# A change to a kernel

A Trainium2 kernel in raw Bass. Each change is traced through the code before it is run; then its result is given, and at the end why.

## The inputs

From the reference program:

~~~python
D_MODEL = 1024
BATCH = 1
SEQ = 1024
DEPTH = 1
D_HEAD = 64
H_SB = 8
H_DSA = 8
H_IDX = 8
D_IDX = 32
SB_W = H_SB * D_HEAD
DSA_W = H_DSA * D_HEAD
IDX_QW = H_IDX * D_IDX
IN_COLS = 3 * SB_W + 3 * DSA_W + IDX_QW + D_IDX + H_IDX + 2 * D_MODEL
D_FF = 4 * D_MODEL
N_META = 16
BLOCK_Q = 128
K_SEL_MAX = 256
ROPE_THETA = 500000.0
RMS_EPS = 1e-6
kernel_name = "hybrid_stickbreak_dsa_gated"
_drawn_inputs = setup_inputs
def setup_inputs(seed: int = 0) -> dict:
    key = jax.random.key(seed)
    ks = jax.random.split(key, 16)
    nrm = lambda k, shape, scale: jax.random.normal(k, shape, jnp.float32) * scale
    return {
        "x": nrm(ks[0], (BATCH, SEQ, D_MODEL), 1.0),
        "meta_tokens": nrm(ks[1], (N_META, D_MODEL), 1.0),
        "w_in": nrm(ks[2], (DEPTH, D_MODEL, IN_COLS), D_MODEL ** -0.5),
        "b_gate": nrm(ks[3], (DEPTH, 2 * D_MODEL), 0.1),
        "w_branch_sb": nrm(ks[4], (DEPTH, SB_W, D_MODEL), SB_W ** -0.5),
        "w_branch_dsa": nrm(ks[5], (DEPTH, DSA_W, D_MODEL), DSA_W ** -0.5),
        "w_out": nrm(ks[6], (DEPTH, D_MODEL, D_MODEL), D_MODEL ** -0.5),
        "g_mix_pre": 1.0 + nrm(ks[7], (DEPTH, D_MODEL), 0.02),
        "g_mix_post": 1.0 + nrm(ks[8], (DEPTH, D_MODEL), 0.02),
        "w_mlp_in": nrm(ks[9], (DEPTH, D_MODEL, D_FF), D_MODEL ** -0.5),
        "w_mlp_out": nrm(ks[10], (DEPTH, D_FF, D_MODEL), D_FF ** -0.5),
        "g_mlp_pre": 1.0 + nrm(ks[11], (DEPTH, D_MODEL), 0.02),
        "g_mlp_post": 1.0 + nrm(ks[12], (DEPTH, D_MODEL), 0.02),
    }
def setup_inputs(seed=0):
    import zlib
    import numpy as np
    out = dict(_drawn_inputs(seed))
    spreads = {}
    factors = {'g_mix_post': 30.502, 'g_mlp_pre': 38.498, 'g_mlp_post': 63.238}
    for name, (base, spread) in spreads.items():
        noise = np.random.default_rng([zlib.crc32(name.encode()), seed]).standard_normal(out[name].shape)
        drawn = base * np.exp(spread * noise) if base else spread * noise
        out[name] = __import__('jax').numpy.asarray(drawn.astype(out[name].dtype))
    for name, factor in factors.items():
        out[name] = (out[name] * factor).astype(out[name].dtype)
    return out
~~~

## The kernel

This version passes the check below. Parts that the changes do not touch are left out, as marked.

~~~python
import itertools
from contextlib import ExitStack
import numpy as np
import concourse.bass as bass
from concourse import mybir
F32, F32R, BF16, I32 = mybir.dt.float32, mybir.dt.float32r, mybir.dt.bfloat16, mybir.dt.int32
ALU, ACT = mybir.AluOpType, mybir.ActivationFunctionType
ds = bass.ds
P = 128
D = 1024
SEQ = 1024
META = 16
T = META + SEQ
KT = D // P
H, DH = 8, 64
HI, DI = 8, 32
DFF = 4 * D
K_SEL = min(256, SEQ // 4)
EPS = 1e-6
NB = SEQ // P
NT = -(-T // P)
LAST = T % P
HALF = 512
# ... lines 24 to 31 left out
FF = DFF // P
# ... lines 33 to 42 left out
HALVES = [(META, META + HALF), (META + HALF, T)]
# ... lines 44 to 56 left out
def even_chunks(keys):
    n = -(-keys // HALF)
# ... lines 59 to 186 left out
SECOND = [(p_, c_) for c_ in range(FF // 8) for p_ in (1, 5, 6, 3, 2, 7, 4)]
N2 = len(SECOND)
IN_X = (1, 6, 7, 4)
CHAIN_PREV = [max([m_ for m_ in range(i_) if (SECOND[m_][0] in IN_X) == (SECOND[i_][0] in IN_X)], default=None) for i_ in range(N2)]
TO_HALF = {1: (0, 0), 2: (0, 0), 6: (0, 1), 3: (0, 1), 4: (1, 0), 5: (1, 1), 7: (1, 1)}
HALF_PREV = [max([m_ for m_ in range(i_) if TO_HALF[SECOND[m_][0]] == TO_HALF[SECOND[i_][0]]], default=None) for i_ in range(N2)]
F_TYPE = {1: 0, 2: 1, 4: 2, 5: 3, 6: 4, 7: 5, 3: 6}
O_W = 16512
O_END = 229312
O_CONST = O_W + 6 * 4096
O_XA = O_CONST + 4608
# ... lines 198 to 201 left out
O_RB = O_BACK + 4 * NB * 1024
# ... lines 203 to 212 left out
def build(nc, x, meta, w_units, b_gate, g_pre, g_post, g_mlp_pre, g_mlp_post, ident, strict, fill,
          rope_i, rope_d, out):
    with ExitStack() as ctx:
        def at(name, shape, dt, off):
            return nc.alloc_sbuf_tensor_at(name, shape, dt, offset=off)
        def sem(name):
            return ctx.enter_context(nc.semaphore(name))
# ... lines 220 to 229 left out
        g_d, o_d = scratch("g_d", 2 * D, SEQ), scratch("o_d", H, 2 * DH, SEQ)
        h1_d = nc.dram_tensor("h1_d", (SEQ, D), F32, kind="Internal").ap()
        w_raw = at("w_raw", [P, 2, KT, P], F32, O_W)
        w_hi = at("w_hi", [P, 2, KT, P], F32R, O_W + 8192)
        w_lo = at("w_lo", [P, 2, KT, P], F32R, O_W + 16384)
# ... lines 235 to 266 left out
        xs = at("xs", [P, NT, D], F32, O_SEL)
        xn = at("xn", [P, 2, D], F32, O_SEL + NT * D * 4)
        g_bc = at("g_bc", [P, D], F32, O_SEL + NT * D * 4 + 8192)
        junk1 = at("junk1", [P, D], F32, O_SEL + NT * D * 4 + 12288)
        with ExitStack() as st:
            tps = [psum(st, f"n_tps{i}", [P, KT, P]) for i in range(2)]
            const_in, id_in, g_in, sq_done, var_done, std_done, r_done = (sem("n_" + n) for n in ("const", "id", "g", "sq", "var", "std", "r"))
# ... lines 274 to 279 left out
            def _(sp):
# ... lines 281 to 287 left out
                sp.dma_start(g_bc[:], g_pre.broadcast_to([P, D])).then_inc(g_in, 16)
# ... lines 289 to 298 left out
            def _(act):
                act.activation(small[:, 30:31], nc.const_aps.tensor(1.0, (P, 1), F32), ACT.Sqrt)
                def first(c):
                    r, s = rows(c), c % 2
                    act.wait_ge(x_in[c], 32 if c == 0 else 16)
                    act.activation(junk1[0:r], xs[0:r, c], ACT.Square, accum_out=small[0:r, s:s + 1]).then_inc(sq_done, 1)
                    act.wait_ge(var_done, c + 1)
                    act.activation(small[0:r, 4 + s:5 + s], small[0:r, 2 + s:3 + s], ACT.Sqrt).then_inc(std_done, 1)
# ... lines 307 to 318 left out
            def _(dve):
                dve.wait_ge(g_in, 16)
                def first(c):
                    r, s = rows(c), c % 2
                    dve.wait_ge(sq_done, c + 1)
                    dve.tensor_scalar(small[0:r, 2 + s:3 + s], small[0:r, s:s + 1], 1.0 / D, EPS, ALU.mult, ALU.add).then_inc(var_done, 1)
                    dve.wait_ge(std_done, c + 1)
                    dve.reciprocal(small[0:r, 6 + s:7 + s], small[0:r, 4 + s:5 + s]).then_inc(r_done, 1)
                    dve.wait_ge(r_done, c + 1)
                    dve.wait_ge(t_done, c - 1) if c >= 2 else None
                    dve.scalar_tensor_tensor(xn[0:r, s], xs[0:r, c], small[0:r, 6 + s:7 + s], g_bc[0:r], ALU.mult, ALU.mult).then_inc(xn_done, 1)
# ... lines 330 to 357 left out
        stage_hi = at("stage_hi", [P, 2, HALF], F32R, O_STAGE)
        stage_lo = at("stage_lo", [P, 2, HALF], F32R, O_STAGE + 4096)
# ... lines 360 to 379 left out
        rp_t1 = at("rp_t1", [P, HALF], F32, O_A + 8 * T)
        rp_t2 = at("rp_t2", [P, HALF], F32, O_A + 8 * T + 2048)
# ... lines 382 to 384 left out
        relu_b = at("relu_b", [P, 4, HALF], F32, O_PT + 4 * T)
        rp_swp = at("rp_swp", [P, HALF], F32, O_PT + 4 * T + 12288)
# ... lines 387 to 392 left out
        with ExitStack() as st:
            bk = [psum(st, f"bk{i}", [P, HALF]) for i in range(8)]
# ... lines 395 to 540 left out
            def _(pool):
# ... lines 542 to 564 left out
                for j in range(NJ // 2 + 1, NJ + 6):
                    for p in range(4):
                        if j == RELOAD[p] + 1:
                            pool.wait_ge(or_in, 64 * (p + 1))
                            pool.tensor_tensor(o_raw[0][:], o_raw[0][:], o_raw[1][:], ALU.add).then_inc(or_sum, 1)
# ... lines 570 to 729 left out
            def _(act):
# ... lines 731 to 780 left out
                def exponent(j):
# ... lines 782 to 787 left out
                    act.activation(a_buf[:, j % 3, 0:keys], n_buf[:, s, 0:keys], ACT.Exp, scale=-1.0, bias=small[:, 16 + s:17 + s],
                                   accum_out=small[:, sum_col(j):sum_col(j) + 1]).then_inc(exp_done, 1)
# ... lines 790 to 865 left out
            def _(dve):
                def rotate(n):
# ... lines 868 to 876 left out
                    dve.tensor_tensor(rp_t1[:, 0:w], pj[b][:, 0:w], rp_cos[:, c0:c1], ALU.mult).then_inc(rope_t1, 1)
                    dve.tensor_tensor(rp_t2[:, 0:w], rp_swp[:, 0:w], rp_sin[:, c0:c1], ALU.mult).then_inc(rope_t2, 1)
                    dve.wait_ge(rope_t1, r + 1)
                    dve.wait_ge(rope_t2, r + 1)
                    dve.tensor_tensor(rp_t1[:, 0:w], rp_t1[:, 0:w], rp_t2[:, 0:w], ALU.add).then_inc(rope_r, 1)
# ... lines 882 to 894 left out
                def accumulate(m):
# ... lines 896 to 899 left out
                    if h == 0:
                        dve.tensor_scalar(dst, relu_b[:, m % 4, 0:c1 - c0], w, None, ALU.mult).then_inc(s_acc, 1)
                    else:
                        dve.wait_ge(s_acc, m - NCH + 1)
                        dve.scalar_tensor_tensor(dst, relu_b[:, m % 4, 0:c1 - c0], w, dst, ALU.mult, ALU.add).then_inc(s_acc, 1)
                def select():
# ... lines 906 to 915 left out
                    for b in range(1, NB):
                        d0 = SOFF[b] + KEYS[b] - P
                        op(dve.tensor_tensor(sc[:, d0:d0 + P], sc[:, d0:d0 + P], fill_f[:], ALU.add))
                        yield 230
                    settle()
                    for j, b in enumerate(range(1, NB)):
                        op(dve.tensor_scalar(counted[:, blk(b)], sc[:, blk(b)], 0.0, None, ALU.is_ge, ALU.add, accum_out=cnt[:, j:j + 1]))
# ... lines 923 to 927 left out
                    op(dve.tensor_scalar(sgn, neg, -2.0, 1.0, ALU.mult, ALU.add))
                    for j, b in enumerate(range(1, NB)):
                        op(dve.tensor_scalar(thr_n[:, j:j + 1], neg[:, j:j + 1], float(KEYS[b] - 2 * K_SEL + 1), float(K_SEL), ALU.mult, ALU.add))
# ... lines 931 to 933 left out
                    for j, b in enumerate(range(1, NB)):
                        op(dve.tensor_scalar(sc[:, blk(b)], sc[:, blk(b)], sgn[:, j:j + 1], None, ALU.mult))
                        yield 150 + 0.6 * KEYS[b]
                    settle()
                    for bit in reversed(range(BITS)):
# ... lines 939 to 941 left out
                        for j, b in enumerate(range(1, NB)):
                            op(dve.tensor_scalar(counted[:, blk(b)], sc[:, blk(b)], cand[:, j:j + 1], None, ALU.is_ge, ALU.add,
                                                 accum_out=cnt[:, j:j + 1]))
# ... lines 945 to 952 left out
                    op(dve.tensor_tensor(thr, cur, sgn, ALU.mult))
                    for j, b in enumerate(range(1, NB)):
                        op(dve.tensor_scalar(sc[:, blk(b)], sc[:, blk(b)], sgn[:, j:j + 1], None, ALU.mult))
                        yield 150 + 0.6 * KEYS[b]
                    settle()
                    for j, b in enumerate(range(1, NB)):
                        op(dve.tensor_scalar(counted[:, blk(b)], sc[:, blk(b)], thr[:, j:j + 1], None, ALU.is_gt, ALU.add,
                                             accum_out=cnt[:, j:j + 1]))
                        yield 150 + 1.04 * KEYS[b]
                    settle()
                    op(dve.tensor_scalar(need, cnt, -1.0, float(K_SEL), ALU.mult, ALU.add))
                    op(dve.memset(mask0, 0.0))
                    yield 300
                    for j, b in enumerate(range(1, NB)):
# ... lines 967 to 972 left out
                        op(dve.tensor_tensor_scan(tmp, tmp, tmp, 0.0, ALU.add, ALU.bypass))
# ... lines 974 to 978 left out
                        op(dve.scalar_tensor_tensor(tmp, sc[:, blk(b)], thr[:, j:j + 1], tmp, ALU.is_equal, ALU.mult))
                        yield 200 + 1.2 * n
                        settle()
                        op(dve.scalar_tensor_tensor(tmp, sc[:, blk(b)], thr[:, j:j + 1], tmp, ALU.is_gt, ALU.add))
                        yield 200 + 1.2 * n
                        settle()
                        op(dve.tensor_scalar(sc[:, blk(b)], tmp, -1.0, -NEG_MASK, ALU.add, ALU.mult))
                        yield 200 + 0.6 * n
                    settle()
                    for b in range(NB):
                        d0 = SOFF[b] + KEYS[b] - P
                        part = sc[:, d0:d0 + P] if b else mask0[:, KEYS[0] - P:KEYS[0]]
                        op(dve.tensor_tensor(part, part, fill_f[:], ALU.add))
                        yield 230
                    settle()
                def stick(j):
# ... lines 995 to 998 left out
                    dve.tensor_tensor_scan(n[:, ::-1], n[:, ::-1], n[:, ::-1], 1.0, ALU.mult, ALU.bypass).then_inc(scan_done, 1)
                    dve.wait_ge(scan_done, j + 1)
                    a = a_buf[:, j % 3, 0:keys]
                    dve.tensor_tensor(a, a, n_buf[:, s, T - keys + 1:T + 1], ALU.mult).then_inc(a_done, 1)
                def logits(j):
# ... lines 1004 to 1010 left out
                    for m, (c0, c1) in enumerate(ZCH[i]):
# ... lines 1012 to 1017 left out
                        dve.tensor_tensor_reduce(n_buf[:, s, c0:c1], bk[2 + z % 2][:, 0:c1 - c0], mask,
                                                 -DH ** -0.5, last, ALU.add, ALU.min, out).then_inc(zd_used, 1)
                        last = out
                def reciprocals(p):
                    dve.wait_ge(exp_done, 16 * (p + 1))
                    dve.reciprocal(small[:, 192 + 16 * p:208 + 16 * p], small[:, 128 + 16 * p:144 + 16 * p]).then_inc(recip, 1)
                def scale_pair(p):
# ... lines 1025 to 1028 left out
                    for half in range(2):
                        n = TPN["r", p, half]
                        src, cols = bk[TP_BANK[n]][:], slice(half * HALF, (half + 1) * HALF)
                        dve.wait_ge(tp_ready, n + 1)
                        if p < 3:
                            dve.tensor_tensor(o_pair[p][:, cols], o_pair[p][:, cols], src, ALU.mult).then_inc(tp_free, 1)
# ... lines 1035 to 1051 left out
                def add_bottom(k):
# ... lines 1053 to 1055 left out
                    dve.tensor_tensor(dst, dst, o_part(k)[DH:P], ALU.add).then_inc(o_free, 1)
# ... lines 1057 to 1106 left out
        f_d = scratch("f_d", FF // 2, 7, P, HALF)
        raw3 = at("raw3", [P, D], F32, O_TOP)
# ... lines 1109 to 1115 left out
        def wide(name, off):
            return at(name, [P, D], F32R, off)
# ... lines 1118 to 1121 left out
        O_SLOTS, O_MH, O_ML = O_XA + 49152, O_RB, O_RB + KT * SEQ * 4
        HT = KT // 2
        gb = at("gb", [P, 2, D], F32, O_SEL)
        rr, nn = at("rr", [P, 2, D], F32, O_BACK), at("nn", [P, 2, D], F32, O_BACK + 8192)
        t2_raw, t3_raw = (at(n, [P, HT, HALF], F32, O_BACK + 16384 + 8192 * i) for i, n in enumerate(("t2_raw", "t3_raw")))
        m_raw = at("m_raw", [P, KT, SEQ], F32, O_ML)
        t_hi = [at(f"t_hi{i}", [P, HT, HALF], F32R, O_XA + 16384 * i) for i in range(3)]
        t_lo = [at(f"t_lo{i}", [P, HT, HALF], F32R, O_XA + 16384 * i + 8192) for i in range(3)]
        junk_m = at("junk_m", [P, D], F32, O_SLOTS + 12288)
        slot_at = [O_SLOTS, O_SLOTS + 4096, O_SLOTS + 8192, O_W + 8192, O_W + 12288, O_SLOTS + 12288]
        s_hi = [at(f"s_hi{r}", [P, HT, P], F32R, o) for r, o in enumerate(slot_at)]
        s_lo = [at(f"s_lo{r}", [P, HT, P], F32R, o + 2048) for r, o in enumerate(slot_at)]
        unit_at = [O_W, O_W + 4096, O_TOP, O_TOP + 4096, O_BACK + 4096, O_BACK + 8192]
        u_raw = [at(f"u_raw{r}", [P, KT, P], F32, o) for r, o in enumerate(unit_at)]
        s13 = [at(f"s13_{x}", [P, HT, P], F32, O_W + 20480 + 2048 * x) for x in range(2)]
        s24 = [at(f"s24_{x}", [P, HT, P], F32, O_SEL + 4096 + 2048 * x) for x in range(2)]
        def pair_of_tiles(name, off):
            return [at(f"{name}{x}", [P, HALF], F32, off + 2048 * x) for x in range(2)]
        c11, c22 = pair_of_tiles("c11_", O_W + 16384), pair_of_tiles("c22_", O_SEL)
        c12, c21 = pair_of_tiles("c12_", O_BACK), pair_of_tiles("c21_", O_BACK + 20480)
        f_s1, f_s2 = pair_of_tiles("f_s1_", O_BACK + 12288), pair_of_tiles("f_s2_", O_BACK + 24576)
        f_s3, f_s4 = pair_of_tiles("f_s3_", O_BACK + 28672), pair_of_tiles("f_s4_", O_BACK + 16384)
        QP = 4
        f_raw = [at(f"f_raw{r}", [P, QP, HALF], F32, O_ML + 16384 * r) for r in range(2)]
        f_hi = [at(f"f_hi{r}", [P, QP, HALF], F32R, O_XA + 16384 * r) for r in range(2)]
        f_lo = [at(f"f_lo{r}", [P, QP, HALF], F32R, O_XA + 16384 * r + 8192) for r in range(2)]
        v_hi = [at(f"v_hi{r}", [P, QP, HALF], F32R, O_MH + 16384 * r) for r in range(2)]
        v_lo = [at(f"v_lo{r}", [P, QP, HALF], F32R, O_MH + 16384 * r + 8192) for r in range(2)]
        b_raw = {n: at(f"b{n}", [P, QP, HALF], F32, o) for n, o in ((11, O_ML + 8192), (12, O_W), (22, O_TOP), (21, O_BACK + 16384))}
# ... lines 1151 to 1156 stand in the diff
        with ExitStack() as st:
            bank = [psum(st, f"bank{i}", [P, 2 * HALF]) for i in range(4)]
            half_bank = [bank[i // 2][:, i % 2 * HALF:(i % 2 + 1) * HALF] for i in range(8)]
            g_in5 = [sem("b_g0"), sem("b_g1")]
            br_done, br_free, add_done, mh_done, ml_done = (sem("b_" + n) for n in ("mm", "free", "add", "mh", "ml"))
            last_out, last_hi = sem("b_last"), sem("b_lhi")
            mix_ps = [bank[i] for i in (0, 1, 2, 0, 1, 2, 0, 1)]
            turn_ps = bank[3][:].rearrange("p (k n) -> p k n", k=KT)
            x_bank, y_bank, z_bank = [[half_bank[4], half_bank[5]], [half_bank[6], half_bank[7]]], half_bank[2:4], half_bank[0:2]
            tile_x, tile_y = [half_bank[i] for i in (4, 5, 0, 1)], [half_bank[i] for i in (2, 3, 6, 7)]
            names = "mix sq var std rec tt res nn turn hhi hlo".split()
            mix_done, sq_sum, var_done, std_done, rec_done, tt_done, res_done, nn_done, turned, hhi, hlo = (sem("t_" + n) for n in names)
            b12_out, t1_part, t1_raw, t1_lo, t2_out, t3_out = (sem("t_" + n) for n in ("b12", "t1p", "t1r", "t1l", "t2r", "t3r"))
            t_rounded, t_rest, t4_raw = (sem("t_" + n) for n in ("trnd", "trest", "t4raw"))
            u_in = [sem(f"m_u{r}") for r in range(RING)]
            w_sum, s_hi_done, s_lo_done, product, copied, added = (sem("m_" + n) for n in ("wsum", "shi", "slo", "prod", "copy", "add"))
            relu_done, squared, f_sum = (sem("m_" + n) for n in ("relu", "sq", "fsum"))
            f_out = [sem(f"m_fout{n}") for n in range(7)]
# ... lines 1175 to 1181 stand in the diff
            block = st.enter_context(nc.Block())
            stat = lambda q, t: small[:, 32 + 8 * q + t:33 + 8 * q + t]
            TSUM_NO = {(p, c): 4 * c + n for c in range(FF // 8) for n, p in enumerate((5, 6, 7, 4))}
            def first_raw(p, j):
                if p == 1:
                    return u_raw[raw_no(j, 0) % RING][:, 0:HT]
                if p == 2:
                    return u_raw[raw_no(j, 0) % RING][:, HT:KT]
                if p == 4:
                    return u_raw[raw_no(j, 1) % RING][:, HT:KT]
                return (s13 if p in (5, 7) else s24)[j % 2][:]
            def second_raw(p):
                return {1: b_raw[11], 2: b_raw[21], 3: b_raw[22], 5: t13, 7: t13, 6: t24, 4: t24}[p]
            def halves(h):
                return slice(2 * h, 2 * h + 2)
            def two_tiles(h):
                return slice(2 * h * P, 2 * (h + 1) * P)
            T_RAW = [t2_raw, t3_raw, t2_raw]
            REST_NO = {(0, 0): 1, (0, 1): 2, (1, 0): 3, (1, 1): 4, (2, 0): 5, (2, 1): 6}
            ROUND_NO = {(0, 0): 3, (1, 0): 5, (0, 1): 7, (1, 1): 8, (2, 0): 9, (2, 1): 10}
            T1_NO = {4: 1, 5: 2, 6: 4, 7: 6}
            @block.sync
            def _(sp):
                for k in range(KT):
                    if k >= 2:
                        sp.wait_ge(br_free, k - 1)
                    for t in range(2):
                        sp.dma_start(gate[:, k % 2, t], g_d[t * D + k * P:t * D + (k + 1) * P, :]).then_inc(g_in5[k % 2], 16)
# ... lines 1210 to 1214 left out
                sp.dma_start(gb[:, 0], g_post.broadcast_to([P, D])).then_inc(gains_in, 16)
                sp.dma_start(gb[:, 1], g_mlp_pre.broadcast_to([P, D])).then_inc(gains_in, 16)
# ... lines 1217 to 1224 left out
                for t in range(NB):
                    sp.wait_ge(res_done, t + 1)
                    sp.dma_start(out[t * P:(t + 1) * P, :], rr[:, t % 2]).then_inc(h1_out[t % 2], 16)
                    if 1 <= t < NB - 1:
                        sp.wait_ge(nn_done, t)
                        sp.wait_ge(h1_out[(t - 1) % 2], 16 * ((t - 1) // 2 + 1))
# ... lines 1231 to 1246 left out
                def load_b(n, c):
                    row = (U_MLP + FF + 8 * c) * P
                    part = w_units[row:row + 8 * P, :].rearrange("(q two p) n -> two p q n", two=2, p=P)[n // 10 - 1]
                    sp.dma_start(b_raw[n][:], part[:, :, (n % 10 - 1) * HALF:(n % 10) * HALF]).then_inc(b_in[n], 16)
# ... lines 1251 to 1258 left out
                for g in range(GROUPS):
                    a, b = 2 * g, 2 * g + 1
                    if g + 1 < GROUPS:
                        for r in (4 * g + 4, 4 * g + 5):
                            if g == 0:
                                sp.wait_ge(h1_out[1], 16 * NB // 2)
# ... lines 1265 to 1278 left out
                        load_b(11, 0)
                        load_f(0)
                        unit_free(4 * GROUPS - 6)
                        unit_free(4 * GROUPS - 5)
                        load_b(22, 0)
                        unit_free(4 * GROUPS - 2)
                        unit_free(4 * GROUPS - 1)
                        load_b(12, 0)
                    store_f(4, a)
                    store_f(4, b)
                    for p in (5, 6, 7):
                        store_f(p, a)
                    for p in (5, 6, 7):
                        store_f(p, b)
                    if g + 1 == GROUPS:
                        sp.wait_ge(product, USE[3, b] + 1)
                        load_f(1)
                    store_f(2, a)
                    store_f(2, b)
                    if g + 1 == GROUPS:
                        load_f(2)
                    store_f(3, a)
                    store_f(3, b)
                for n in range(7):
                    sp.wait_ge(f_out[n], 32 * GROUPS)
                unit_free(4 * GROUPS - 3)
                load_b(21, 0)
                sp.wait_ge(product, N1)
                for i in range(2, N2):
# ... lines 1308 to 1313 stand in the diff
                        if p == 3:
                            sp.wait_ge(t_sum, 2 * (TSUM_NO[5, c] + 1))
                            sp.wait_ge(vl, 2 * (7 * c + 1))
                            load_b(11, c + 1)
                        elif p == 4:
                            sp.wait_ge(t_sum, 2 * (TSUM_NO[7, c] + 1))
                            load_b(12, c + 1)
                            sp.wait_ge(vl, 2 * (7 * c + 4))
                            load_b(22, c + 1)
                    if c and p == 5:
# ... lines 1324 to 1332 stand in the diff
                    if k < KT - 1:
                        pool.wait_ge(br_free, k + 1)
                        pool.tensor_tensor(gated[:, k % 2, 0], gated[:, k % 2, 0], gated[:, k % 2, 1], ALU.add).then_inc(add_done, 1)
                    rest_unit(pool, U_BRANCH + k + 2, (U_BRANCH + k) % 2)
                for v in range(V0, U_MLP):
                    pool.wait_ge(hi_done, v + 1)
                    pool.tensor_tensor(row_lo[v - U_OUT], raw_ring[(v - V0) % 3], row_hi[v - U_OUT].bitcast(F32), ALU.subtract).then_inc(lo_done, 1)
                def diff_rest(n, h):
                    cols = two_tiles(h)
                    pool.wait_ge(t_rounded, ROUND_NO[n, h])
                    pool.tensor_tensor(t_lo[n][:, :, cols], T_RAW[n][:, :, cols], t_hi[n][:, :, cols].bitcast(F32), ALU.subtract).then_inc(t_rest, 1)
                for k in range(N1):
                    pool.wait_ge(s_hi_done, k + 1)
                    pool.tensor_tensor(s_lo[k % RING][:], first_raw(*FIRST[k]), s_hi[k % RING][:].bitcast(F32), ALU.subtract).then_inc(s_lo_done, 1)
                    if k == 5:
                        pool.wait_ge(nn_done, NB)
                        diff_rest(0, 0)
                        diff_rest(0, 1)
                    if k == 9:
                        diff_rest(1, 0)
                        diff_rest(1, 1)
                    if k == 11:
                        diff_rest(2, 0)
# ... lines 1356 to 1362 stand in the diff
            @block.tensor
            def _(pe):
                for k in range(KT):
                    u = U_BRANCH + k
                    pe.wait_ge(lo_done, u + 1)
                    if k >= 2:
                        pe.wait_ge(br_free, k - 1)
                    for t in range(2):
                        outs = [(bank[2 * (k % 2) + t][:, c * HALF:(c + 1) * HALF], c * HALF, (c + 1) * HALF) for c in range(2)]
                        mm = unit_mm(pe, u % 2, o_hi, o_lo, outs, kts=range(4 * t, 4 * t + 4),
                                     before=lambda kt: pe.wait_ge(last_out, 2) if k == 0 and kt == KT - 1 else None)
                    mm.then_inc(br_done, 1)
                def row_pass(ps, a_hi, a_lo, k, cols, first, last):
                    for n, (a, w) in enumerate(((a_hi, row_hi[k]), (a_lo, row_hi[k]), (a_hi, row_lo[k]))):
                        for c in range(2):
                            mm = pe.matmul(ps[:, c * HALF:(c + 1) * HALF], a[:, cols], w[:, c * HALF:(c + 1) * HALF],
                                           start=first and n == 0, stop=last and n == 2)
                    return mm
                def mix_tile(t, ks):
                    for k in ks:
                        if t == 0:
                            pe.wait_ge(lo_done, U_OUT + k + 1)
                            pe.wait_ge(ml_done, k + 1)
                        mm = row_pass(mix_ps[t], m_hi[:, k], m_lo[:, k], k, slice(t * P, (t + 1) * P), k == 0, k == KT - 1)
                    if k == KT - 1:
                        mm.then_inc(mix_done, 1)
                def turn(t):
                    pe.wait_ge(nn_done, t + 1)
                    if t:
# ... lines 1392 to 1395 left out
                def operand(p):
                    one, two = slice(0, HALF), slice(HALF, SEQ)
# ... lines 1398 to 1447 left out
                def outer(i):
                    p, c = SECOND[i]
                    r = i % 2
                    for t in range(QP):
                        dst = (tile_x if p in IN_X else tile_y)[t]
                        if CHAIN_PREV[i] is not None:
                            pe.wait_ge(acc_done, 4 * CHAIN_PREV[i] + t + 1)
# ... lines 1455 to 1460 left out
                        for q in range(QP):
                            if t == 0 and q % 2 == 0:
                                pe.wait_ge(fl, 2 * i + q // 2 + 1)
                                pe.wait_ge(vl, 2 * i + q // 2 + 1)
# ... lines 1465 to 1487 left out
                for i in range(N2):
                    outer(i)
            @block.scalar
            def _(act):
# ... lines 1492 to 1507 left out
                def round_second(i, h):
# ... lines 1509 to 1515 left out
                    else:
                        act.wait_ge(t_sum, 2 * TSUM_NO[p, c] + h + 1)
# ... lines 1518 to 1557 left out
                for t in range(NB + 1):
                    if t < NB:
                        act.wait_ge(mix_done, t + 1)
                        act.activation(junk_m[:], mix_ps[t][:], ACT.Square, accum_out=stat(0, t)).then_inc(sq_sum, 1)
                        act.wait_ge(var_done, 2 * t + 1)
                        act.activation(stat(2, t), stat(1, t), ACT.Sqrt).then_inc(std_done, 1)
# ... lines 1564 to 1571 left out
                    if t < NB:
                        act.wait_ge(res_done, t + 1)
                        act.activation(junk_m[:], rr[:, t % 2], ACT.Square, accum_out=stat(4, t)).then_inc(sq_sum, 1)
                        if t == NB - 1:
                            early_copy(t - 1)
                        act.wait_ge(var_done, 2 * t + 2)
                        act.activation(stat(6, t), stat(5, t), ACT.Sqrt).then_inc(std_done, 1)
                        if t == NB - 1:
                            act.wait_ge(sq_sum, 2 * NB)
# ... lines 1581 to 1587 left out
                def square(dst, p, j):
                    n = SQ_NO[p, j]
                    act.wait_ge(relu_done, n + 1)
                    act.activation(dst[:], dst[:], ACT.Square).then_inc(squared, 1)
                def inner_out(k):
# ... lines 1593 to 1600 left out
                    elif p == 6:
                        if g:
                            act.wait_ge(f_sum, FS_NO[3, j - 2] + 1)
                        else:
                            act.wait_ge(h1_out[0], 16 * NB // 2)
                            act.wait_ge(nn_done, NB)
                        act.copy(c12[x][:], x_bank[g % 2][x]).then_inc(copied, 1)
                    elif p == 5:
                        if g:
                            act.wait_ge(f_sum, FS_NO[1, j - 2] + 1)
                            act.wait_ge(f_out[2], 32 * g)
                        act.copy(c22[x][:], y_bank[x]).then_inc(copied, 1)
                    else:
                        if g:
                            act.wait_ge(f_sum, FS_NO[4, j - 2] + 1)
                            act.wait_ge(f_out[1], 32 * g)
                        act.activation(c21[x][:], x_bank[g % 2][x], ACT.Relu).then_inc(relu_done, 1)
                        square(c21[x], p, j)
                def inner_square(k):
                    p, j = FIRST[k]
                    dst = {2: c11, 7: c22, 3: c12}[p][j % 2]
                    act.wait_ge(added, ADD_NO[p, j] + 1)
                    act.activation(dst[:], dst[:], ACT.Relu).then_inc(relu_done, 1)
                    square(dst, p, j)
                for k in range(N1):
                    if k and FIRST[k - 1][0] in (2, 7, 3) and k not in (3, 4):
                        inner_square(k - 1)
                    if FIRST[k][0] in (1, 6, 5, 4):
                        inner_out(k)
                    if k + RING < N1:
                        round_first(k + RING)
                    if k in (4, 5):
                        inner_square(k - 2)
                        diff_round(2, k - 4)
                    if N1 - 6 <= k < N1 - 4:
                        round_second(0, k - (N1 - 6))
# ... lines 1637 to 1648 stand in the diff
                dve.wait_ge(last_hi, 1)
                dve.tensor_tensor(o_lo[:, KT - 1, :], o_pair[3][:], o_hi[:, KT - 1, :].bitcast(F32), ALU.subtract).then_inc(last_out, 1)
                for k in range(KT):
                    dve.wait_ge(g_in5[k % 2], (k // 2) * 32 + 32)
                    dve.wait_ge(br_done, k + 1)
                    dve.tensor_tensor(gated[:, k % 2, 0], bank[2 * (k % 2)][:], gate[:, k % 2, 0], ALU.mult)
                    dve.tensor_tensor(gated[:, k % 2, 1], bank[2 * (k % 2) + 1][:], gate[:, k % 2, 1], ALU.mult).then_inc(br_free, 1)
                    if k == KT - 1:
                        dve.wait_ge(br_free, KT)
                        dve.tensor_tensor(gated[:, k % 2, 0], gated[:, k % 2, 0], gated[:, k % 2, 1], ALU.add).then_inc(add_done, 1)
                    dve.wait_ge(mh_done, k + 1)
                    dve.tensor_tensor(m_lo[:, k, :], gated[:, k % 2, 0, :], m_hi[:, k, :].bitcast(F32), ALU.subtract).then_inc(ml_done, 1)
                def split_dve(t):
                    cols = slice(t * P, (t + 1) * P)
                    if t < 4:
                        dve.wait_ge(hhi, t + 1)
                        dve.tensor_tensor(m_lo[:, :, cols], turn_ps, m_hi[:, :, cols].bitcast(F32), ALU.subtract).then_inc(hlo, 1)
                        return
                    early = slice((t - 4) * P, (t - 3) * P)
                    dve.wait_ge(turned, t + 1)
                    dve.wait_ge(hlo, t)
                    t1 = m_raw[:, 0:HT, cols]
                    dve.tensor_tensor(t1, turn_ps[:, 0:HT], m_hi[:, 0:HT, early].bitcast(F32), ALU.subtract).then_inc(t1_part, 1)
                    dve.wait_ge(t1_part, t - 3)
                    dve.tensor_tensor(t1, t1, m_lo[:, 0:HT, early].bitcast(F32), ALU.subtract).then_inc(t1_raw, 1)
                    if t != NB - 2:
                        split_rest(t)
                def split_rest(t):
# ... lines 1677 to 1695 left out
                def weight_sum(s, j):
                    even, odd = (u_raw[raw_no(j, o) % RING] for o in range(2))
                    x = j % 2
                    if s == 1:
# ... lines 1700 to 1703 left out
                        out_, a, b, op = s13[x], odd[:, 0:HT], odd[:, HT:KT], ALU.add
# ... lines 1705 to 1720 left out
                for t in range(NB + 1):
                    if t < NB:
# ... lines 1723 to 1727 left out
                        dve.wait_ge(sq_sum, 2 * t + 1)
                        dve.tensor_scalar(stat(1, t), stat(0, t), 1.0 / D, EPS, ALU.mult, ALU.add).then_inc(var_done, 1)
                        dve.wait_ge(std_done, 2 * t + 1)
                        dve.reciprocal(stat(3, t), stat(2, t)).then_inc(rec_done, 1)
                        dve.wait_ge(rec_done, 2 * t + 1)
                        if t >= 2:
                            dve.wait_ge(turned, t - 1)
                        dve.scalar_tensor_tensor(nn[:, s], mix_ps[t][:], stat(3, t), gb[:, 0], ALU.mult, ALU.mult).then_inc(tt_done, 1)
                        dve.wait_ge(tt_done, t + 1)
                        dve.wait_ge(x_in[s], 16 * (t // 2 + 1))
                        dve.tensor_tensor(rr[:, s], nn[:, s], rr[:, s], ALU.add).then_inc(res_done, 1)
                    if t >= 1:
                        split_dve(t - 1)
                    if t < NB:
                        dve.wait_ge(sq_sum, 2 * t + 2)
                        dve.tensor_scalar(stat(5, t), stat(4, t), 1.0 / D, EPS, ALU.mult, ALU.add).then_inc(var_done, 1)
                        if t == NB - 1:
                            split_rest(t - 1)
                        dve.wait_ge(std_done, 2 * t + 2)
                        dve.reciprocal(stat(7, t), stat(6, t)).then_inc(rec_done, 1)
                        dve.wait_ge(rec_done, 2 * t + 2)
                        dve.scalar_tensor_tensor(nn[:, s], rr[:, s], stat(7, t), gb[:, 1], ALU.mult, ALU.mult).then_inc(nn_done, 1)
# ... lines 1750 to 1753 left out
                def fourth_raw(h):
# ... lines 1755 to 1758 left out
                    dve.tensor_tensor(t2_raw[:, :, cols], t2_raw[:, :, cols], m_lo[:, HT:KT, cols].bitcast(F32), ALU.add).then_inc(t4_raw, 1)
# ... lines 1760 to 1763 left out
                def inner_add(k):
# ... lines 1765 to 1769 left out
                    dve.tensor_tensor(dst[x][:], src[x], dst[x][:], ALU.add).then_inc(added, 1)
                def f_sums(j):
# ... lines 1772 to 1778 left out
                    dve.tensor_tensor(f_s1[x][:], c12[x][:], c22[x][:], ALU.add).then_inc(f_sum, 1)
# ... lines 1780 to 1791 left out
                def rest_second(i, h):
                    r = i % 2
                    dve.wait_ge(vh, 2 * i + h + 1)
                    dve.tensor_tensor(v_lo[r][:, halves(h)], second_raw(SECOND[i][0])[:, halves(h)], v_hi[r][:, halves(h)].bitcast(F32),
                                      ALU.subtract).then_inc(vl, 1)
                    dve.wait_ge(fh, 2 * i + h + 1)
                    dve.tensor_tensor(f_lo[r][:, halves(h)], f_raw[r][:, halves(h)], f_hi[r][:, halves(h)].bitcast(F32), ALU.subtract).then_inc(fl, 1)
                def t_sums(i):
# ... lines 1800 to 1810 left out
                    if free in SECOND:
                        dve.wait_ge(vl, 2 * (SECOND.index(free) + 1))
# ... lines 1813 to 1817 left out
                    if TSUM_NO[p, c]:
                        dve.wait_ge(t_sum, 2 * TSUM_NO[p, c])
                    for h in range(2):
                        dve.tensor_tensor(dst[:, halves(h)], a[:, halves(h)], b[:, halves(h)], ALU.subtract).then_inc(t_sum, 1)
# ... lines 1822 to 1827 left out
                            f_sums(i)
                        if q == 4:
                            f_fourth(i)
                    if p in (2, 7, 3):
                        inner_add(k)
                    if k == 3:
                        weight_sum(4, 0)
                        weight_sum(4, 1)
                        fourth_raw(0)
                        fourth_raw(1)
                    elif g and n in (1, 2):
                        weight_sum(3, 2 * g + n - 1)
                        weight_sum(4, 2 * g + n - 1)
                    if g + 1 < GROUPS and n in ((6, 7) if g else (10, 11)):
                        for x in range(2):
                            weight_sum(n - (5 if g else 9), 2 * g + 2 + x)
                    if N1 - 6 <= k < N1 - 4:
                        rest_second(0, k - (N1 - 6))
                    if k == N1 - 4:
                        t_sums(1)
                f_fourth(FF // 2 - 1)
                def outer_add(i, t):
                    p, c = SECOND[i]
                    a, b = TO_HALF[p]
                    dst = acc[:, 4 * a + t, b * HALF:(b + 1) * HALF]
                    src = (tile_x if p in IN_X else tile_y)[t]
                    dve.wait_ge(tile_done, 4 * i + t + 1)
                    if HALF_PREV[i] is None:
                        dve.tensor_copy(dst, src).then_inc(acc_done, 1)
# ... lines 1857 to 1873 stand in the diff
                            rest_second(i, h)
                    if i + 1 < N2 and SECOND[i + 1][0] in (5, 6, 7, 4):
# ... lines 1876 to 1885 stand in the diff
    from concourse.bass_utils import run_bass_kernel_spmd as _run
    f = lambda a: np.ascontiguousarray(np.asarray(a))
    w_in, w1, w2 = f(w_in)[0], f(w_mlp_in)[0], f(w_mlp_out)[0]
    def unit(rows, c0, w=P):
        blk = np.zeros((D, P), np.float32)
        blk[:, :w] = rows[:, c0:c0 + w]
        return blk.reshape(KT, P, P).transpose(1, 0, 2).reshape(P, KT * P)
    def cols(rows_of):
        pick = np.zeros((D, P), np.float32)
        for r, c in rows_of:
            pick[:, r] = w_in[:, c]
        return unit(pick, 0)
    kx, qx, wx = 3328, 3072, 3360
    units = [cols([(64 * n + HI * d + h, qx + DI * h + 4 * n + d) for n in range(2) for h in range(HI) for d in range(4)]
                  + [(64 * n + 32 + d, kx + 4 * n + d) for n in range(2) for d in range(4)]),
             cols([(HI * d + h, qx + DI * h + 8 + d) for h in range(HI) for d in range(16)]),
             cols([(HI * d + h, qx + DI * h + 24 + d) for h in range(HI) for d in range(8)] + [(64 + d, kx + 8 + d) for d in range(24)]
                  + [(96 + h, wx + h) for h in range(HI)])]
    units += [cols([(H * d + h, c + DH * h + d) for h in range(H) for d in range(16)]) for c in (1536, 2048)]
    for p in range(4):
        units += [unit(w_in, c + P * p) for c in (512, 0, 1024)]
    units += [cols([(H * d + h, c + DH * h + 16 + 16 * n + d) for h in range(H) for d in range(16)]) for c in (1536, 2048) for n in range(3)]
    units += [unit(w_in, 2560 + P * p) for p in range(4)]
    units += [unit(w_in, 3368 + P * j) for j in range(2 * KT)]
    branches = np.concatenate([f(w_branch_sb)[0], f(w_branch_dsa)[0]], axis=0)
    units += [unit(branches, P * j) for j in range(KT)]
    units += [f(w_out)[0][P * j:P * j + P] for j in range(KT)]
    units += [unit(w1, j * P) for j in range(FF)]
    units += [w2[j * P:(j + 1) * P] for j in range(FF)]
# ... lines 1915 to 1935 left out
    out = nc.dram_tensor("out", (SEQ, D), F32, kind="ExternalOutput").ap()
    build(nc, *aps, out)
    r = _run(nc, [arrays], core_ids=[0])
    return r.results[0]["out"].reshape(1, SEQ, D)
~~~

## The check

Each version is built for the chip and then run in the instruction-level simulator with its race detector on. The run must end, and the outputs must be finite and agree with the reference within bounds. A version can fail by a data race, a semaphore race, a deadlock, NaN or inf, wrong values, a read of memory that it has not written, or a refusal by the build. The simulator fills memory that was never written with NaN and refuses most reads of bytes that still belong to an earlier tile.

## Change 1, to the kernel above

~~~diff
--- before.py
+++ after.py
@@ -1151,6 +1151,7 @@
         t13 = at("t13", [P, QP, HALF], F32, O_ML + 24576)
         t24 = at("t24", [P, QP, HALF], F32, O_SEL)
         acc = at("acc", [P, NB, D], F32, O_XA + 32768)
+        fin = {4 + n: at(f"fin{n}", [P, D], F32, (O_ML + 8192 + 4096 * n) if n < 2 else O_W + 4096 * (n - 2)) for n in range(4)}
         g_fin = at("g_fin", [P, D], F32, O_BACK + 24576)
         junk = at("junk", [P, D], F32, O_BACK + 28672)
         scaled = [at(f"scaled{n}", [P, D], F32, O_W + 8192 + 4096 * n if n < 4 else O_BACK + 4096 * (n - 4)) for n in range(NB)]
@@ -1175,7 +1176,7 @@
             f_in = [sem("n_f0"), sem("n_f1")]
             b_in = {n: sem(f"n_b{n}") for n in (11, 12, 21, 22)}
             t_sum, fh, fl, vh, vl, tile_done, acc_done = (sem("n_" + n) for n in ("tsum", "fh", "fl", "vh", "vl", "tile", "acc"))
-            scaled_done = sem("t_scaled")
+            scaled_done, out_done, fin_in = sem("t_scaled"), sem("t_out"), sem("t_fin")
             gains_in, stored_out = sem("t_gains"), sem("t_stored")
             x_in = [sem("t_x0"), sem("t_x1")]
             h1_out = [sem("t_h0"), sem("t_h1")]
@@ -1308,6 +1309,17 @@
                     p, c = SECOND[i]
                     if i > 2:
                         load_f(i)
+                    if i == N2 - 4:
+                        for n in range(2):
+                            sp.wait_ge(h1_out[n], 16 * NB // 2)
+                        sp.wait_ge(t_sum, 2 * (TSUM_NO[5, c] + 1))
+                        sp.wait_ge(vl, 2 * (7 * c + 1))
+                        for t in (4, 5):
+                            sp.dma_start(fin[t][:], out[t * P:(t + 1) * P, :]).then_inc(fin_in, 16)
+                    if i == N2 - 1:
+                        sp.wait_ge(t_sum, 2 * (TSUM_NO[7, c] + 1))
+                        for t in (6, 7):
+                            sp.dma_start(fin[t][:], out[t * P:(t + 1) * P, :]).then_inc(fin_in, 16)
                     if i == 8:
                         sp.dma_start(g_fin[:], g_mlp_post.broadcast_to([P, D])).then_inc(gains_in, 16)
                     if c + 1 < FF // 8:
@@ -1324,9 +1336,12 @@
                         sp.wait_ge(t_sum, 2 * (TSUM_NO[4, c - 1] + 1))
                         sp.wait_ge(vl, 14 * c)
                         load_b(21, c)
-                for i in range(2):
-                    sp.wait_ge(h1_out[i], 16 * NB // 2)
-                sp.wait_ge(stored_out, 16 * NB)
+                for t in range(4, NB):
+                    parts = ((0, D),) if t < NB - 1 else ((0, HALF), (HALF, D))
+                    for c0, c1 in parts:
+                        sp.wait_ge(out_done, t - 3 if c0 == 0 else 5)
+                        sp.dma_start(out[t * P:(t + 1) * P, c0:c1], fin[t][:, c0:c1]).then_inc(stored_out, 16)
+                sp.wait_ge(stored_out, 16 * (NB + 1))
             @block.gpsimd
             def _(pool):
                 for k in range(KT):
@@ -1356,7 +1371,7 @@
                         diff_rest(2, 1)
                 for i in range(2):
                     pool.wait_ge(h1_out[i], 16 * NB // 2)
-                for n in range(NB):
+                for n in range(4):
                     t = n
                     pool.wait_ge(scaled_done, n + 1)
                     pool.dma_start(out[t * P:(t + 1) * P, :], scaled[n][:], accum_op=ALU.add).then_inc(stored_out, 16)
@@ -1637,12 +1652,22 @@
                 for i in range(1, N2):
                     for h in range(2):
                         round_second(i, h)
-                for n in range(NB):
-                    t = n
-                    act.wait_ge(acc_done, 4 * (N2 - 3 if n < 4 else N2 - 1) + n % 4 + 1)
+                def last_root(n):
+                    act.wait_ge(var_done, 2 * NB + n + 1 if n < 4 else 2 * NB + n + 5)
+                    act.activation(stat(10, n), stat(9, n), ACT.Sqrt).then_inc(std_done, 1)
+                for t in range(4):
+                    act.wait_ge(acc_done, 4 * (N2 - 3) + t + 1)
                     act.activation(junk[:], acc[:, t], ACT.Square, accum_out=stat(8, t)).then_inc(sq_sum, 1)
-                    act.wait_ge(var_done, 2 * NB + n + 1)
-                    act.activation(stat(10, t), stat(9, t), ACT.Sqrt).then_inc(std_done, 1)
+                    last_root(t)
+                for t in range(4, NB):
+                    act.wait_ge(acc_done, 4 * (N2 - 2) + t - 3)
+                    act.wait_ge(sq_sum, 2 * NB + t)
+                    act.activation(junk[:, HALF:D], acc[:, t, HALF:D], ACT.Square, accum_out=stat(12, t)).then_inc(sq_sum, 1)
+                for t in range(4, NB):
+                    act.wait_ge(acc_done, 4 * (N2 - 1) + t - 3)
+                    act.wait_ge(sq_sum, 2 * NB + t + 4)
+                    act.activation(junk[:, 0:HALF], acc[:, t, 0:HALF], ACT.Square, accum_out=stat(8, t)).then_inc(sq_sum, 1)
+                    last_root(t)
             @block.vector
             def _(dve):
                 dve.tensor_tensor(o_pair[3][:], o_pair[3][:], r_last[:], ALU.mult).then_inc(last_out, 1)
@@ -1857,17 +1882,34 @@
                     else:
                         dve.wait_ge(acc_done, 4 * HALF_PREV[i] + t + 1)
                         dve.tensor_tensor(dst, dst, src, ALU.add).then_inc(acc_done, 1)
-                def last_norm(n):
-                    t = n
-                    dve.wait_ge(sq_sum, 2 * NB + n + 1)
+                def last_scale(t):
+                    dve.wait_ge(std_done, 2 * NB + t + 1)
+                    dve.reciprocal(stat(11, t), stat(10, t)).then_inc(rec_done, 1)
+                    dve.wait_ge(rec_done, 2 * NB + t + 1)
+                def last_norm(t):
+                    dve.wait_ge(sq_sum, 2 * NB + t + 1)
                     dve.tensor_scalar(stat(9, t), stat(8, t), 1.0 / D, EPS, ALU.mult, ALU.add).then_inc(var_done, 1)
-                    dve.wait_ge(std_done, 2 * NB + n + 1)
-                    dve.reciprocal(stat(11, t), stat(10, t)).then_inc(rec_done, 1)
-                    dve.wait_ge(rec_done, 2 * NB + n + 1)
-                    if n == 0:
+                    last_scale(t)
+                    if t == 0:
                         dve.wait_ge(gains_in, 48)
-                        dve.wait_ge(vl, 2 * (N2 - 2))
-                    dve.scalar_tensor_tensor(scaled[n][:], acc[:, t], stat(11, t), g_fin[:], ALU.mult, ALU.mult).then_inc(scaled_done, 1)
+                    dve.scalar_tensor_tensor(scaled[t][:], acc[:, t], stat(11, t), g_fin[:], ALU.mult, ALU.mult).then_inc(scaled_done, 1)
+                def right_gain(t):
+                    dve.tensor_tensor(scaled[t][:, HALF:D], acc[:, t, HALF:D], g_fin[:, HALF:D], ALU.mult).then_inc(scaled_done, 1)
+                    dve.wait_ge(sq_sum, 2 * NB + t + 1)
+                    dve.tensor_scalar(stat(13, t), stat(12, t), 1.0 / D, EPS, ALU.mult, ALU.add).then_inc(var_done, 1)
+                def left_gain(t):
+                    dve.wait_ge(acc_done, 4 * (N2 - 1) + t - 3)
+                    dve.tensor_tensor(scaled[t][:, 0:HALF], acc[:, t, 0:HALF], g_fin[:, 0:HALF], ALU.mult).then_inc(scaled_done, 1)
+                def final_row(t):
+                    dve.wait_ge(sq_sum, 2 * NB + t + 5)
+                    dve.wait_ge(var_done, 2 * NB + t + 1)
+                    dve.tensor_scalar(stat(9, t), stat(8, t), 1.0 / D, stat(13, t), ALU.mult, ALU.add).then_inc(var_done, 1)
+                    last_scale(t)
+                    dve.wait_ge(scaled_done, t + 5)
+                    dve.wait_ge(fin_in, 64)
+                    for c0, c1 in ((0, D),) if t < NB - 1 else ((0, HALF), (HALF, D)):
+                        dve.scalar_tensor_tensor(fin[t][:, c0:c1], scaled[t][:, c0:c1], stat(11, t), fin[t][:, c0:c1],
+                                                 ALU.mult, ALU.add).then_inc(out_done, 1)
                 for i in range(1, N2 + 1):
                     if i < N2:
                         for h in range(2):
@@ -1876,10 +1918,21 @@
                         t_sums(i + 1)
                     for t in range(QP):
                         outer_add(i - 1, t)
-                        if i - 1 in (N2 - 3, N2 - 1) and t:
-                            last_norm((0 if i - 1 == N2 - 3 else 4) + t - 1)
-                    if i - 1 in (N2 - 3, N2 - 1):
-                        last_norm(3 if i - 1 == N2 - 3 else NB - 1)
+                        if i - 1 == N2 - 3 and t:
+                            last_norm(t - 1)
+                        if i - 1 == N2 - 2 and t:
+                            dve.wait_ge(acc_done, 4 * (N2 - 2) + t)
+                            right_gain(t + 3)
+                        if i - 1 == N2 - 1:
+                            left_gain(t + 4)
+                            if t:
+                                final_row(t + 3)
+                    if i - 1 == N2 - 3:
+                        last_norm(3)
+                    if i - 1 == N2 - 2:
+                        dve.wait_ge(acc_done, 4 * (N2 - 1))
+                        right_gain(NB - 1)
+                final_row(NB - 1)
 def kernel(x, meta_tokens, w_in, b_gate, w_branch_sb, w_branch_dsa, w_out, g_mix_pre, g_mix_post,
            w_mlp_in, w_mlp_out, g_mlp_pre, g_mlp_post):
     import concourse.bacc as _bacc
~~~

### Trace

1. Hunks in order.
 - Adds `fin[4..7]`: two tiles at O_ML+8192 and O_ML+12288, two at O_W and O_W+4096.
 - Adds semaphores `out_done` and `fin_in`.
 - SP: at i == N2-4 and i == N2-1, loads rows 4 to 7 of `out` into `fin`.
 - SP tail: stores rows 4 to 7 from `fin`, then waits stored_out ≥ 16*(NB+1). The tail h1_out waits move earlier.
 - Pool: accumulates only n < 4.
 - ACT: squares of rows 4 to 7 are split by column half, using `stat(12)` for the right half and `stat(8)` for the left.
 - DVE: adds `last_scale`, `right_gain`, `left_gain` and `final_row`; `last_norm` loses a `vl` wait.
 - DVE loop: new placement of these calls.

2. Which acc halves finish when? FF = 32, so N2 = 28. The last c is 3, with i = 21..27 for p = 1,5,6,3,2,7,4. TO_HALF gives rows 0-3 left: p 1,2 (last i=25). Rows 0-3 right: p 6,3 (last i=24). Rows 4-7 right: p 5,7 (last i=26). Rows 4-7 left: p 4 (i=27). Hence N2-3 completes rows 0-3, N2-2 the right of rows 4-7, and N2-1 the left. The split matches the data.

3. Bytes of `fin`. f_raw[0] covers O_ML..+8192 and f_raw[1] O_ML+16384..+24576. t13 starts at O_ML+24576. v_lo[1] ends at O_MH+32768 = O_ML. So fin4 and fin5 cover exactly b_raw[11], while fin6 and fin7 (O_W..O_W+8192) cover exactly b_raw[12]. scaled[0] begins at O_W+8192, which leaves no overlap with `fin`.

4. Can fin4/5 land while b_raw[11] is still read? Its direct reader is p=1 through `second_raw`: ACT rounds it, and DVE `rest_second` follows after `vh`. The body of `t_sums` is partly left out. The reload of b11 for c+1 at p == 3 waits `t_sum` for 5 and `vl` 2*(7c+1). Those readers are repeated each c, and the new SP code at i=24 (p=3, c=3) waits the same two: t_sum 2*(12+0+1) = 26 and vl 2*22 = 44. Each `rest_second` adds one `vl`, and each i has two of them, so 44 means i=21 has finished, its ACT read included through vh. The reload that filled b11 for c=3 was itself consumed by that step. Ordered.

5. fin6/7 over b_raw[12]: `second_raw` never returns b12, so only sums read it. At i=27, SP waits t_sum 2*(14+1) = 30, again the guard that the printed b12 reload uses. The total is 32, so 30 is reachable: DVE calls t_sums(26) in iteration i=25. SP has already issued load_f(27) before this wait, so nothing it owes is held back. At i=24 the needed t_sums(22) comes from DVE iteration 21. No cycle.

6. DRAM reads of `out`: the h1 rows were stored with h1_out[t % 2], four each, 64 in full. SP waits both to 16*NB//2 = 64 before the first fin load, and the i=27 loads follow on the same sequencer. DVE takes `fin_in` ≥ 64, the full count of four DMAs; no partial threshold shares it. Pool accumulates rows 0-3 only, disjoint from SP's rows 4-7.

7. ACT counts. sq_sum stands at 16. Rows 0-3 give 17..20, the right halves 21..24, the left halves 25..28. Right square t=4 waits acc_done 4*26+1 = 105, t=7 waits 108. Left t=4 waits 109, t=7 waits 112. The reused `junk` needs write order: right waits sq_sum 16+t (20..23), left waits 20+t (24..27), each exactly the previous count.

8. DVE counts. last_norm(0..3) waits sq_sum 17..20 and raises var_done to 20. right_gain(4..7) waits sq_sum 21..24, which are the right squares, and raises var_done to 24. final_row(4) waits sq_sum 25 and var_done 21, the latter covering stat(13,4); it raises var_done to 25. last_root(4) waits 2*NB+4+5 = 25. Row 7: sq_sum 28, var_done 24 then 28, root waits 28. std_done and rec_done are one per row, 16+t+1 throughout.

9. Is there a deadlock around i=26 and 27? In iteration i-1 = 26, after outer_add t=1, DVE waits acc_done 105 and calls right_gain(4); ACT needs only 105 and its finished row-3 root. After t=3 it waits 108 and calls right_gain(7). In iteration i-1 = 27, t=1: outer_add, left_gain(5), final_row(4); ACT's left square 4 needs 109, already made. ACT then waits for var_done 25 from this same final_row, which asks nothing further of ACT before it. The middle and last rows repeat this, with final_row(7) after the loop. last_norm(0) needs ACT past round_second(27); t_sums(27) was issued earlier in that DVE iteration. It closes.

10. Same-engine hazards on DVE. The warning is that DRAIN does not protect a read after write. right_gain reads acc after a wait of acc_done 104+t. left_gain waits 108+t-3. final_row reads both halves of scaled[t] after scaled_done t+5: 4 from last_norm, 4 right, then left_gain(4) is the 9th, and row 7 needs 12. stat(11,t) is guarded by rec_done. Covered.

11. The removed `vl` wait: was it guarding scaled[0..3]? These span O_W+8192..O_W+24576, and no second-phase operand printed lies there. First-phase occupants (s_hi 3 and 4, c11, s13) were finished: SP waits every f_out and product N1 before its second loop, whose loads lead to vh/fh waits by DVE. scaled[4..7] span O_BACK..+16384, while b_raw[21] starts at +16384. So that wait protected nothing in the printed layout. g_fin is still guarded by gains_in 48, passed once by last_norm(0) before right_gain uses it.

12. Statistics columns: stat(12,t) is 132..135, stat(13,t) is 140..143. The `sum_col` sums belonged to the previous phase.

13. Values and legality: stat13 = right/D + EPS; stat9 = left/D + stat13, the full mean square plus one EPS. The operand mix of an immediate and a [P,1] pointer is fp32 on both sides; the Trainium skill's DVE scalar-operands page treats an immediate as fp32 whatever the other scalar is. scaled = acc*g, then times 1/std, plus the h1 row: the same result the accumulating DMA gave. The in-place fin output has identical input and output patterns.

14. Tail: out_done is 1,2,3 for rows 4-6 and 4,5 for the halves of row 7; SP waits 1,2,3,4,5. stored_out gets four Pool DMAs plus five SP DMAs, 9*16 = 144 = 16*(NB+1). The only wait is for the total, so mixed completions cannot satisfy it early. It is now raised from both a software and a hardware queue. The skill's DMA page advises a dedicated semaphore, zero at first DMA use; Pool's first store follows scaled_done 1 and normally precedes SP's by a wide gap. A small residual risk.

15. Weighing: counts, layout and algebra agree. The riskiest new access is the fin4/5 load over b_raw[11], closed by `sp.wait_ge(vl, 2 * (7 * c + 1))` together with the t_sum wait for 5. What remains is the shared stored_out and the unseen t_sums body. The forecast is a pass.

Verdict before the run: it passes the check (chance of passing: 88 in 100).

### Result

The version failed with a semaphore race.

~~~text
SemaphoreRace: SP (I-12829) increments semaphore 250:t_stored from 64 to 80 and is not ordered after Pool (I-19958)'s wait for it >= 64, which can be met by Pool (I-13123) (incremented it to 16), Pool (I-13125) (incremented it to 32), Pool (I-13127) (incremented it to 48), Pool (I-13129) (incremented it to 64) and also by Pool (I-13125) (incremented it to 32), Pool (I-13127) (incremented it to 48), Pool (I-13129) (incremented it to 64) and this update: on hardware the wait may pass after either.
~~~

## Trying a fix

Pool waits for `t_stored` >= 64, met by its four accumulating DMAs (16, 32, 48, 64); SP's update from 64 to 80 is unordered with that wait. No such wait is printed after Pool's loop, so it is likely one the build adds to drain Pool's own DMAs. `range(NB)` became `range(4)`, so Pool's total is now 64, but the new SP stores also raise `stored_out`. They follow `out_done`, which orders them after neither Pool's wait nor its DMA completions. An SP completion could replace one of Pool's 16. Step 14 saw the sharing but counted only SP's wait for the total. SP's stores need a semaphore Pool does not raise. `fin_in` serves: its four loads end at 64, and each store follows DVE's `fin_in` wait through `out_done`. No semaphore need be added beside number 250.

~~~diff
--- before.py
+++ after.py
@@ -1341,6 +1341,7 @@
                     for c0, c1 in parts:
                         sp.wait_ge(out_done, t - 3 if c0 == 0 else 5)
-                        sp.dma_start(out[t * P:(t + 1) * P, c0:c1], fin[t][:, c0:c1]).then_inc(stored_out, 16)
-                sp.wait_ge(stored_out, 16 * (NB + 1))
+                        sp.dma_start(out[t * P:(t + 1) * P, c0:c1], fin[t][:, c0:c1]).then_inc(fin_in, 16)
+                sp.wait_ge(fin_in, 16 * 9)
+                sp.wait_ge(stored_out, 16 * 4)
             @block.gpsimd
             def _(pool):
~~~

`stored_out` is raised by Pool alone and ends at 64. `fin_in` takes four loads and five stores, 9*16 = 144. Later DVE waits for 64 may meet store increments, but every store follows `out_done` 1, hence all four loads that those waits count, so they are safe. SP still waits for every output DMA. The remaining risk is a second fault hidden by this one, perhaps in the left-out sums. Chance of passing: 89 in 100.

The patched version passed the check.

The run confirms that with SP's row stores off `stored_out` the race is gone and no other fault shows; the patched version was not run on a chip. It cures the fault: Pool's count has one source again, SP still waits for all nine output DMAs, and no wait is added before any DMA. The run does not show where Pool's wait comes from; the try marks its origin as likely only.

## Why change 1 failed

An increment that a wait for at least a count did not count is safe when it is ordered after the wait, or after the increments that the wait counted. It races when it is ordered after neither and can stand in for one that the wait counted. SP's first row store was in that third case against Pool's wait. The Trainium skill's DMA page gives the physical side: DMAs in flight that share a semaphore can fill each other's count.

Before the change all of `stored_out` came from Pool's own stores, 8 × 16 = 128, so no other queue could stand in for a missing one.

On a chip Pool's wait could pass before its last row lands. SP's closing wait still asked for all 144, and what follows Pool's wait is not shown, so harm is unclear (not run).

The trace in hindsight. Step 14 went wrong. It saw the semaphore raised "from both a software and a hardware queue", yet it wrote "The only wait is for the total, so mixed completions cannot satisfy it early" and relied on a first store that "normally precedes SP's by a wide gap".

It took the printed waits for all the waits and used a likely timing as an order. The printed code gave a warning, though it does not show Pool's wait: Pool contributes exactly 64, SP's stores wait on `out_done`, and no printed line orders them after the Pool DMAs. The advice to dedicate one semaphore, which the step cited, was set aside as a small residual risk.

The recounts of `sq_sum`, `var_done` and `scaled_done` in steps 7, 8 and 10 hold. The patched version keeps them.

To carry over. When a change lets further DMAs raise a completion semaphore, ask which waits on it are for less than the new total, and remember that one may stand outside the printed code. An increment that such a wait does not count, and that is ordered neither after the wait nor after the increments that it counted, can stand in for one of them; a correct wait for the grand total does not protect a wait for one queue's share.
